# A change to a kernel

A Trainium2 kernel in raw Bass. Each change is traced through the code before it is run; then its result is given, and at the end why.

## The inputs

From the reference program:

~~~python
D_MODEL = 1024
BATCH = 1
SEQ = 256
DEPTH = 2
DA_HEADS = 4
DA_HEAD_DIM = 64
DA_QK_WIDTH = DA_HEADS * 2 * DA_HEAD_DIM
DA_WIDTH = DA_HEADS * 2 * DA_HEAD_DIM
MLA_HEADS = 8
MLA_Q_RANK = 256
MLA_KV_RANK = 128
MLA_NOPE = 64
MLA_ROPE = 32
MLA_V = 64
MLA_QK = MLA_NOPE + MLA_ROPE
MLA_WIDTH = MLA_HEADS * MLA_V
SSM_D_INNER = D_MODEL
SSM_HEAD_DIM = 64
SSM_HEADS = SSM_D_INNER // SSM_HEAD_DIM
SSM_GROUPS = 4
SSM_STATE = 128
SSM_CONV = 4
SSM_CHUNK = 128
SSM_CONV_DIM = SSM_D_INNER + 2 * SSM_GROUPS * SSM_STATE
FFN_DIM = 2816
FFN_CONV = 3
REL_BUCKETS = 32
REL_MAX_DIST = 128
ROPE_THETA = 10000.0
Q_BLOCK = 128
EPS = 1e-6
_IN_SIZES = (DA_QK_WIDTH, DA_QK_WIDTH, DA_WIDTH, MLA_Q_RANK, MLA_KV_RANK, MLA_ROPE,
             SSM_D_INNER, SSM_CONV_DIM, SSM_HEADS, 3 * D_MODEL)
IN_COLS = sum(_IN_SIZES)
_IN_OFFSETS = tuple(int(v) for v in np.cumsum(_IN_SIZES)[:-1])
f32 = jnp.float32
DEPTH_2 = 1
HEAD_DIM = 64
MIX_WIDTH = D_MODEL
A_WIDTH = A_HEADS * HEAD_DIM
def setup_inputs(seed=0):
    out = dict(first_inputs(seed))
    for name, value in second_inputs(seed + 1).items():
        if name != "x":
            out[name + "_2"] = value
    return out
def setup_inputs(seed=0):
    import zlib
    import numpy as np
    out = dict(_drawn_inputs(seed))
    spreads = {}
    factors = {'norm_mix': 3.187,
     'da_q_norm': 8.0,
     'da_k_norm': 5.042,
     'da_subln': 3.604,
     'mla_q_a_norm': 6.997,
     'mla_kv_a_norm': 5.219,
     'mla_q_norm': 5.474,
     'mla_k_norm': 8.0,
     'ssm_conv_b': 3.344,
     'ssm_norm': 2.969,
     'q_norm_g_2': 7.758,
     'k_norm_g_2': 4.533,
     'out_norm_a_g_2': 25.531,
     'out_norm_b_g_2': 25.237,
     'router_group_b_2': 33.344,
     'router_expert_b_2': 51.016,
     'final_norm_g_2': 7.548,
     'norm2_g_2': 8.0}
    for name, (base, spread) in spreads.items():
        noise = np.random.default_rng([zlib.crc32(name.encode()), seed]).standard_normal(out[name].shape)
        drawn = base * np.exp(spread * noise) if base else spread * noise
        out[name] = __import__('jax').numpy.asarray(drawn.astype(out[name].dtype))
    for name, factor in factors.items():
        out[name] = (out[name] * factor).astype(out[name].dtype)
    return out
~~~

## The kernel

This version passes the check below. Parts that the changes do not touch are left out, as marked.

~~~python
from contextlib import ExitStack
import numpy as np
import concourse.bass as bass
from concourse import mybir
F32 = mybir.dt.float32
I32 = mybir.dt.int32
ALU = mybir.AluOpType
ACT = mybir.ActivationFunctionType
AX = mybir.AxisListType.X
P = 128
D = 1024
SEQ = 256
T = SEQ // P
KT = D // P
DEPTH = 2
EPS = 1e-6
NEG = -1e30
DA_H, DA_D = 4, 64
# ... lines 19 to 21 left out
SM_H, SM_D, SM_G, SM_N = 16, 64, 4, 128
FFN = 2816
FT = FFN // P
BUCKETS, MAX_DIST = 32, 128
LAM_INIT = [0.8 - 0.6 * float(np.exp(-0.3 * l)) for l in range(DEPTH)]
C_Q, C_K, C_V, C_ML = 0, 512, 1024, 1536
ML_W = Q_RANK + KV_RANK + ML_R
# ... lines 29 to 32 left out
H2, D2 = 8, 64
GROUPS, EPG, DE = 4, 8, 512
EXPERTS = GROUPS * EPG
PAIRS, AT_ONCE = EXPERTS // 2, 2
CAP = P // AT_ONCE
OVER = SEQ * 2 // (CAP + 1)
# ... lines 39 to 50 left out
K_THC = K_LNC + 512
K_GRP = K_THC + 1
# ... lines 53 to 59 stand in the diff
    vectors = np.zeros((P, X_END), np.float32)
    for l in range(DEPTH):
        for at, x in ((V_FW, v["ffn_conv_w"][l]), (V_FB, v["ffn_conv_b"][l]), (V_ADA, v["ada_b"][l]), (V_NM, v["norm_mix"][l]),
                      (V_NF, v["norm_ffn"][l]), (V_SN, v["ssm_norm"][l]), (V_QA, v["mla_q_a_norm"][l]), (V_KVA, v["mla_kv_a_norm"][l]),
                      (V_SUB, v["da_subln"][l]), (V_SW, v["ssm_conv_w"][l]), (V_SB, v["ssm_conv_b"][l]),
# ... lines 65 to 71 stand in the diff
    table = np.asarray(v["rel_bias"], np.float32)
    shifted = np.concatenate([np.zeros((1, DA_H), np.float32), table[:-1]])
    vectors[:, X_TAB:X_END] = np.tile(np.concatenate([table, shifted], 1), (P // BUCKETS, 1))
    spread = np.concatenate([np.concatenate([np.asarray(v[name][l], np.float32).reshape(-1) for name in
                                             ("mla_q_norm", "mla_k_norm", "ssm_dt_bias", "ssm_a_log", "ssm_d", "da_lambda")])
                             for l in range(DEPTH)])[None]
    positions = np.asarray(v["positions"], np.int32).reshape(SEQ)
    places = np.zeros((P, SEQ + T + 64), np.int32)
# ... lines 80 to 86 stand in the diff
    k[:, K_ID:K_ID + P] = np.eye(P)
    k[:, K_TRI:K_TRI + P] = i[:, None] <= i[None, :]
# ... lines 89 to 92 left out
    k[:, K_INV:K_INV + 16] = np.float32(THETA) ** (-np.arange(0, ML_R, 2, dtype=np.float32) / np.float32(ML_R))
    half = BUCKETS // 2
# ... lines 95 to 127 left out
assert DEPTH == 2 and ADA_ORDER[-ADA_AHEAD:] == list(range(ADA_AHEAD))
# ... lines 129 to 132 left out
STATIC = PAIRS * PAIR_CHUNKS
# ... lines 134 to 139 stand in the diff
GROUPS_OF_LOAD = ((0, 1), (2, 3), (4, 5), ())
STEP_BUFFERS = 8
X_COLS, X_COLS2, X_C = 0, DEPTH * 384, DEPTH * 384 + W_END
X_TAB, X_END = X_C + KT, X_C + KT + 2 * DA_H
# ... lines 144 to 160 left out
LU = Use(LAYER_USES)
# ... lines 162 to 173 left out
def program(nc, a, consts, put_rows, out):
    ctx = ExitStack()
    with ctx:
        def sb(name, shape, dt=F32):
            return ctx.enter_context(nc.sbuf_tensor(name, [P] + shape, dt))[:]
        def sem(name):
            return ctx.enter_context(nc.semaphore(name))
        def bc(ap, axis, n):
            ap = ap.unsqueeze(axis)
            shape = list(ap.shape)
            shape[axis] = n
            return ap.to_broadcast(shape)
        def shaped(ap, *shape):
            if len(shape) == 1:
                return ap
            names = "abcd"[:len(shape)]
            return ap.rearrange(f"p ({' '.join(names)}) -> p {' '.join(names)}", **dict(zip(names, shape)))
        ring = sb("ring", [SLOTS, SLOT])
        xT = sb("xT", [KT, SEQ])
        hT = sb("hT", [KT, SEQ])
        kc = sb("kc", [K_END])
        ones = sb("ones", [P])
        epsc = sb("epsc", [2])
        cact = sb("cact", [KT])
        vectors = sb("vectors", [X_END])
        cols, cols2 = shaped(vectors[:, X_COLS:X_COLS2], DEPTH, 384), vectors[:, X_COLS2:X_C]
        rows = sb("rows", [DEPTH, R_END])
        biasm = sb("biasm", [DA_H, 384])
# ... lines 202 to 216 left out
        yT = sb("yT", [8, SEQ])
# ... lines 218 to 222 left out
        S = view(0, 1024)
# ... lines 224 to 254 left out
        sqx = view(8704, KT, SEQ)
# ... lines 256 to 270 left out
        places = sb("places", [SEQ + T + 64], I32)
# ... lines 272 to 289 left out
        S2 = [zb[:, i, :] for i in range(2)]
        PT2 = [shaped(yT[:, 4 * i:4 * i + 4, :].rearrange("p h n -> p (h n)"), 8, P) for i in range(2)]
# ... lines 292 to 294 left out
        rb2 = late[:, 416:452]
# ... lines 296 to 300 left out
        pmT = view(13824, 2, SEQ)
        h2t = shaped(zb.rearrange("p t n -> p (t n)"), T, D)
# ... lines 303 to 310 stand in the diff
        m1, m2, o1, o2nd, ev, vm = r(180, T), r(182, T), r(184, T, EPG), r(200, T, EPG), r(216, T, EPG), r(232, T)
        w1, w2, gate8, ssq = r(234, T), r(236, T), r(240, T, EPG), r(288, 2, T)
        sel8, sel = r(256, T, EPG), r(292, T, EXPERTS)
        spare = hT.rearrange("p k n -> p (k n)")
        h = lambda at, *shape: shaped(spare[:, at:at + int(np.prod(shape))], *shape)
# ... lines 316 to 321 left out
        nmx = sb("nmx", [8])
# ... lines 323 to 339 left out
        acc = [ctx.enter_context(nc.psum_tensor(f"acc{b}", [P, 1024], F32))[:] for b in range(2)]
        aux = ctx.enter_context(nc.psum_tensor("aux", [P, 1024], F32))[:]
        aux2 = ctx.enter_context(nc.psum_tensor("aux2", [P, 512], F32))[:]
# ... lines 343 to 358 left out
        x_sq, x_ss, x_rt, h_scaled, h_ready = (sem(n) for n in ("x_sq", "x_ss", "x_rt", "h_scaled", "h_ready"))
        x_new = sem("x_new")
# ... lines 361 to 365 left out
        s_full, s_max, p_exp, w_mix = (sem(n) for n in ("s_full", "s_max", "p_exp", "w_mix"))
        t_full, t_out, o_full, o_out = (sem(n) for n in ("t_full", "t_out", "o_full", "o_out"))
# ... lines 368 to 377 left out
        merged_b, merged = sem("merged_b"), sem("merged")
# ... lines 379 to 386 stand in the diff
        og_ready, pos_full, routed = sem("og_ready"), sem("pos_full"), sem("routed")
        pm_ready, gx_full, gx_out, pt_full, pt_out = (sem(n) for n in ("pm_ready", "gx_full", "gx_out", "pt_full", "pt_out"))
# ... lines 389 to 395 stand in the diff
            if name.startswith("dn"):
# ... lines 397 to 435 left out
        def _(sp):
            sp.dma_start(xin, a["x"].rearrange("b (t p) n -> p (b t) n", p=P)).then_inc(x_in, 16)
            sp.dma_start(kc[:, P:], consts[:, P:]).then_inc(kc_in, 16)
# ... lines 439 to 441 left out
            for i, (l, name) in enumerate(CHUNKS):
                s = i % SLOTS
                if i < SLOTS:
                    sp.wait_ge(*((part_ready, 3), (dn_done, 5), (part_ready, 4), (dn_done, 6))[i])
                else:
                    sp.wait_ge(*release_of(*CHUNKS[i - SLOTS]))
                if name == "ml":
                    dst = shaped(ring[:, s, 0:8 * (ML_W + SM_H)], 8, ML_W + SM_H)
                    w = a["w_in"][l:l + 1].rearrange("l (k p) n -> p (l k) n", p=P)
                    sp.dma_start(dst[:, :, 0:ML_W], w[:, :, C_ML:C_ML + ML_W]).then_inc(landed[s], 16)
                    sp.dma_start(dst[:, :, ML_W:], w[:, :, C_DT:C_DT + SM_H]).then_inc(landed[s], 16)
                elif name.startswith("up"):
                    n = int(name[2:])
                    w = a["ffn_w_up"][l:l + 1].rearrange("l (k p) (h n) -> p (l k) h n", p=P, h=2)
                    dst = shaped(ring[:, s, :], KT, 2, 256)
                    sp.dma_start(dst[:, :, 0, :], w[:, :, 0, 256 * n:256 * n + 256]).then_inc(landed[s], 16)
                    sp.dma_start(dst[:, :, 1, :], w[:, :, 1, 256 * n:256 * n + 256]).then_inc(landed[s], 16)
                else:
                    at = 0
                    for src, size, k in layer_source(name, l):
                        sp.dma_start(shaped(ring[:, s, at:at + size], k, size // k), src).then_inc(landed[s], 16)
# ... lines 463 to 466 left out
            def expert_load(n):
                c = n % PAIR_CHUNKS
                expert = n // PAIR_CHUNKS * AT_ONCE + c % AT_ONCE
                sp.dma_start(slots8[n % W_SLOTS], expert_source(expert, c // AT_ONCE)).then_inc(expert_in[n % W_SLOTS], 16)
            def mid_done(name, pieces):
                sp.wait_ge(acc_full[MU.buf[name]], MU.full[name] + pieces)
            sp.wait_ge(*release_of(DEPTH - 1, "bc1"))
# ... lines 474 to 480 stand in the diff
                if i < SLOTS:
                    sp.wait_ge(*release_of(*CHUNKS[i - SLOTS]))
# ... lines 483 to 495 left out
            sp.wait_ge(t2_out, 6)
            expert_load(3)
            sp.wait_ge(oT_out, 2)
# ... lines 499 to 504 left out
            for n in range(W_SLOTS, STATIC):
                sp.wait_ge(spent, n - W_SLOTS + 1)
                expert_load(n)
            sp.wait_ge(routed, 1)
            trips = sp.value_load(meta[0:1, 0:1], min_val=1, max_val=OVER)
            with sp.Fori(0, trips) as i:
                expert = sp.value_load(meta[0:1, bass.ds(i + 1, 1)], min_val=0, max_val=EXPERTS - 1)
                for c in range(LOOP_CHUNKS):
# ... lines 513 to 518 stand in the diff
                for src, dst in ins_outs:
                    n = src.shape[0]
                    last = pe.transpose(dst, src, ident[0:n, 0:n])
                last.then_inc(signal, 1)
# ... lines 523 to 528 left out
            def norm_sum(before, squared=sqx):
                for k in range(KT):
                    if k % 2 == 0:
                        pe.wait_ge(x_sq, 2 * before + k // 2 + 1)
                    mm = pe.matmul(aux2[:, 0:SEQ], ones, squared[:, k, :], start=(k == 0), stop=(k == KT - 1))
                mm.then_inc(x_ss, 1)
            def ada_sum(i, signal, value):
                pe.wait_ge(signal, value)
                part = partial_of(i)
# ... lines 538 to 552 left out
            for i in range(ADA_AHEAD):
# ... lines 554 to 559 left out
                if i == 3:
                    pe.drain().then_inc(early_full, 1)
# ... lines 562 to 567 left out
            for l in range(DEPTH):
# ... lines 569 to 800 left out
                for half in range(2):
                    pe.wait_ge(merged, 2 * l + half + 1)
# ... lines 803 to 818 left out
                for i in range(6):
# ... lines 820 to 824 left out
                    for k, f in order:
                        dst = (acc[LU.buf["dn0"]], aux)[f // 4][:, SEQ * (f % 4):SEQ * (f % 4) + SEQ]
# ... lines 827 to 839 left out
            def mid_token_chunk(name, width, between=None):
# ... lines 841 to 843 left out
                for t in range(T):
                    for k in range(KT):
                        if name == MID_CHUNKS[0] and t == 0:
                            wait_tile(1, k)
                        mm = pe.matmul(acc[b][:, 512 * t:512 * t + width], hT[:, k, P * t:P * t + P], w[:, k, :],
                                       start=(k == 0), stop=(k == KT - 1))
                    mm.then_inc(acc_full[b], 1)
# ... lines 851 to 857 stand in the diff
            mid_token_chunk("m_kva", 256)
# ... lines 859 to 868 left out
            def scores(u):
                t, first, b = u // 2 % 2, 2 * (u % 2), 1 - u % 2
                for i in range(2):
                    for m in range(2):
# ... lines 873 to 879 stand in the diff
                else:
                    pe.wait_ge(b2_n, 1)
                j0, src = 2 * (n % 2), (qb2, kb2)[n // 2]
                transposes([(src[:, t, P * (j0 + j):P * (j0 + j) + P], pmod[:, SEQ * j + P * t:SEQ * j + P * t + P])
# ... lines 884 to 892 left out
            for u in range(8):
                if u < 7:
# ... lines 895 to 922 stand in the diff
            for half in range(2):
                pe.wait_ge(oT_out, half + 1)
                for j in range(4):
                    for k in range(4 * half, 4 * half + 4):
                        mm = pe.matmul(acc[b][:, SEQ * j:SEQ * j + SEQ], w[:, k, P * j:P * j + P], hT[:, k, :],
                                       start=(k == 0 and j % 2 == 0), stop=(k == KT - 1), skip_group_check=True)
                    if half:
                        mm.then_inc(acc_full[b], 1)
            w, b = shaped(mid_arrived("m_wo1"), KT, 512), MU.buf["m_wo1"]
            for j in range(4):
                for k in range(KT):
                    mm = pe.matmul(acc[b][:, SEQ * j:SEQ * j + SEQ], w[:, k, P * j:P * j + P], hT[:, k, :],
# ... lines 935 to 941 stand in the diff
                        wait_tile(2, k)
                    mm = pe.matmul(pmod[:, 128 + 36 * t:128 + 36 * (t + 1)], hT[:, k, P * t:P * t + P], rwt[:, k, :],
# ... lines 944 to 977 left out
            def down(c0, full_of, each=AT_ONCE, step=1):
# ... lines 979 to 981 left out
                for k in range(4):
                    for n in range(2):
                        for e in range(each):
                            w = shaped(slots8[(c0 + e) % W_SLOTS], 4, D)
                            mm = pe.matmul(aux[rows_ * e:rows_ * e + rows_, 512 * n:512 * n + 512], heT[:, k, rows_ * e:rows_ * e + rows_],
                                           w[:, k, 512 * n:512 * n + 512], start=(k == 0), stop=(k == 3))
# ... lines 988 to 1000 stand in the diff
                b, c0 = q % 2, PAIR_CHUNKS * q
                pe.wait_ge(gx_out, q + 1)
                hidden(c0, b, acc[b][:, 0:512], static_in)
# ... lines 1004 to 1008 left out
                hidden(c0 + AT_ONCE, b, acc[b][:, 512:1024], static_in)
# ... lines 1010 to 1016 stand in the diff
                if q < PAIRS - 1:
                    pe.wait_ge(pt_out, q + 1)
# ... lines 1019 to 1025 stand in the diff
            scatter(0, 1)
            pe.wait_ge(routed, 1)
            trips = pe.value_load(meta[0:1, 0:1], min_val=1, max_val=OVER)
            with pe.Fori(0, trips) as i:
                def loop_in(n):
                    s = n % W_SLOTS
                    pe.wait_ge(expert_in[s], i * 16 + (EXPERT_BASE[s] + 16 * (n // W_SLOTS + 1)))
                pe.wait_ge(pm_ready, i + (PAIRS + 1))
# ... lines 1034 to 1040 stand in the diff
                turn()
                pe.wait_ge(he_out, i + (PAIRS + 1))
                down(STATIC + 2, loop_in, 1, LOOP_STEP - 2)
# ... lines 1044 to 1055 stand in the diff
            copy = lambda dst, src: act.activation(dst, src, ACT.Copy)
            act.dma_start(kc[:, 0:P], consts[:, 0:P]).then_inc(x_in, 16)
            act.dma_start(places, a["places"]).then_inc(places_in, 16)
            act.dma_start(vectors, a["vectors"]).then_inc(vectors_in, 16)
            act.dma_start(rows.rearrange("p l n -> p (l n)"), a["spread"].to_broadcast([P, DEPTH * R_END])).then_inc(rows_in, 16)
            act.wait_ge(vectors_in, 16)
            act.activation(cact, vectors[:, X_C:X_C + KT], ACT.Silu).then_inc(c_silu, 1)
            for t in range(T):
                act.wait_ge(pro_t, t + 1)
                copy(xT[:, :, P * t:P * t + P], shaped(aux, KT, P)).then_inc(pro_e, 1)
            act.drain().then_inc(x_new, 4)
            def squares(before, squared=sqx):
                for i in range(4):
                    act.wait_ge(x_new, 2 * before + i + 1)
                    act.activation(squared[:, 2 * i:2 * i + 2, :], xT[:, 2 * i:2 * i + 2, :], ACT.Square).then_inc(x_sq, 1)
            def root(dst, src, n, signal):
                act.activation(dst, src, ACT.Sqrt, bias=epsc[:, 0:1], scale=1.0 / n).then_inc(*signal)
# ... lines 1073 to 1075 left out
            for g in range(STEP_GROUPS):
                act.wait_ge(bias_full, 2 * g + 2)
                copy(bias1[:, g, :] if g < 4 else bias0[:, g - 4, :], acc[1][:, 512 * (g % 2):512 * (g % 2) + 512]).then_inc(bias_out, 1)
            act.drain().then_inc(acc_free[1], 1)
            for l in range(DEPTH):
# ... lines 1081 to 1090 left out
                def gate(name, first, last):
                    n, c = {"a": 0, "b": 1, "c": 1}[name[1]], int(name[2])
                    for j in range(first, last):
                        src = full(name, j | 1)
# ... lines 1095 to 1097 left out
                def exps(n, blocks):
                    act.wait_ge(s_max, l * 6 + n + 1)
                    for i, s in enumerate(blocks):
                        last = act.activation(s, s, ACT.Exp, bias=nmx[:, i:i + 1], accum_out=psums[:, i:i + 1])
                    last.then_inc(p_exp, 1)
# ... lines 1103 to 1122 left out
                for i, name in enumerate(("q", "k")):
                    for t in range(T):
                        src = full(name, t)[:, 512 * t:512 * t + 512]
# ... lines 1126 to 1194 left out
                for n in range(3):
                    t, h0, nh, nk = [(0, 0, 8, 1), (1, 0, 4, 2), (1, 4, 4, 2)][n]
                    exps(3 + n, [S[:, P * nk * i:P * nk * (i + 1)] for i in range(nh)])
                    for u in range(T):
                        if n < 2:
                            src = full(f"z{n}", u)[:, 512 * u:512 * u + 512]
# ... lines 1201 to 1226 left out
                def squares_y(part):
                    t = part and 1
                    act.wait_ge(y_gated, 3 * l + part + 1)
                    for g in ((0, 1, 2, 3), (0, 1), (2, 3))[part]:
                        act.activation((th, sqy)[t][:, 256 * g:256 * g + 256], y[:, t, 256 * g:256 * g + 256], ACT.Square,
                                       accum_out=ss[:, SM_G * t + g:SM_G * t + g + 1])
                    act.drain()
# ... lines 1234 to 1247 left out
                copy(stT, aux).then_inc(st_out, 1)
# ... lines 1249 to 1271 left out
                squares(4 * l + 4)
# ... lines 1273 to 1279 stand in the diff
            def mid_full(name, piece):
                act.wait_ge(acc_full[MU.buf[name]], MU.full[name] + piece + 1)
                return acc[MU.buf[name]]
            for t in range(T):
                src = mid_full("m_qa", t)[:, 512 * t:512 * t + 512]
                copy(qa2[:, t, :], src)
                last = act.activation(sqa2[:, t, :], src, ACT.Square)
            last.then_inc(acc_free[MU.buf["m_qa"]], 1)
            for t in range(T):
                src = mid_full("m_kva", t)[:, 512 * t:512 * t + 256]
# ... lines 1290 to 1302 left out
            copy(qTa2.rearrange("p h n -> p (h n)"), aux).then_inc(t2_out, 1)
            copy(vb2[:, 0, :], mid_full("m_vb", 0)[:, 0:512])
            act.wait_ge(t2, 2)
            copy(kTa2.rearrange("p h n -> p (h n)"), aux[:, 0:512]).then_inc(t2_out, 1)
            copy(vb2[:, 1, :], mid_full("m_vb", 1)[:, 512:1024]).then_inc(acc_free[MU.buf["m_vb"]], 1)
            def squares_out(n):
                act.wait_ge(on_full, n + 1)
                for t in range(T):
# ... lines 1311 to 1325 stand in the diff
            squares_out(1)
# ... lines 1327 to 1332 stand in the diff
            act.wait_ge(lg_sub, 1)
# ... lines 1334 to 1336 left out
            def take_gathered(b, bank, n):
                act.wait_ge(gx_full, n)
                copy(xg[:, b], shaped(acc[bank], KT, P)).then_inc(gx_out, 1)
                act.wait_ge(pt_full, n)
                copy(pmT[:, b], pmod[:, 256:256 + SEQ]).then_inc(pt_out, 1)
            def silu(b, whole):
                act.wait_ge(spent, whole)
                act.activation(hs, acc[b][:, 0:DE], ACT.Silu).then_inc(g_silu, 1)
            def turn_back(n):
                act.wait_ge(he_t, n)
                copy(heT, shaped(aux2, 4, P)).then_inc(he_out, 1)
            def take_down(whole):
                act.wait_ge(spent, whole)
                copy(ygs, aux).then_inc(yg_out, 1)
# ... lines 1351 to 1358 left out
            trips = act.value_load(meta[0:1, 0:1], min_val=1, max_val=OVER)
            with act.Fori(0, trips) as i:
                take_gathered(0, 1, i + (PAIRS + 1))
# ... lines 1362 to 1375 stand in the diff
            pool.memset(tab, 0.0)
            pool.memset(cwide, 0.0)
            pool.memset(epsc[:, 0:1], EPS)
            pool.memset(epsc[:, 1:2], 1.0).then_inc(fill, 1)
        @block.vector
        def _(dve):
            D_ = dve.drain
            tt, ts, stt = dve.tensor_tensor, dve.tensor_scalar, dve.scalar_tensor_tensor
# ... lines 1384 to 1392 left out
            def angles():
# ... lines 1394 to 1409 left out
                half = 3.1415925
# ... lines 1411 to 1417 left out
                ts(turns, turns, half, -half, ALU.min, ALU.max).then_inc(rope_ang, 1)
# ... lines 1419 to 1426 left out
            def ada_partial(i, before, slot, landed_value):
# ... lines 1428 to 1430 left out
                w, part = shaped(ring[:, slot, :], KT, 512), partial_of(i)
# ... lines 1432 to 1456 left out
            for l in range(DEPTH):
# ... lines 1458 to 1728 left out
                for i in range(2):
                    part, total = (gates[:, n, 4 * i:4 * i + 4, :].rearrange("p k n -> p (k n)") for n in (1, 0))
                    stt(part, part, 1.0, full(f"bc{i}", 3), ALU.add, ALU.mult).then_inc(*free(f"bc{i}"))
                    D_()
                    tt(total, total, part, ALU.add).then_inc(merged, 1)
# ... lines 1734 to 1772 left out
            def norm_x(n, gain):
                dve.wait_ge(x_rt, 2 * DEPTH + n)
                dve.reciprocal(rstd, rstd)
                D_()
# ... lines 1777 to 1783 stand in the diff
            dve.tensor_reduce(ss[:, 0:16], sqa2.rearrange("p t (h d) -> p (t h) d", d=D2), AX, ALU.add)
            dve.tensor_reduce(ss[:, 16:20], sqk2.rearrange("p t (h d) -> p (t h) d", d=D2), AX, ALU.add).then_inc(a2_ss, 1)
            dve.wait_ge(a2_rt, 1)
            dve.reciprocal(rs[:, 0:20], rs[:, 0:20])
            D_()
            qh, kh = qa2.rearrange("p t (h d) -> p (t h) d", d=D2), ka2.rearrange("p t (h d) -> p (t h) d", d=D2)
# ... lines 1790 to 1801 left out
            for i in range(2):
                for t in range(T):
                    dve.tensor_copy(kd2[:, t, :, i, :], shaped(ka2[:, t, :], 2, D2))
# ... lines 1805 to 1808 left out
            rope2(kb2, H2, K_LC, K_LS)
# ... lines 1810 to 1819 stand in the diff
                D_()
                for t in range(T):
                    last = ts(o2[n][:, t, :], o2[n][:, t, :], ssq[:, n, t:t + 1], None, ALU.mult)
                last.then_inc(on_n, 1)
            def output_T(n):
                dve.wait_ge(oT_t, n + 1)
                gain = cols2[:, (W_OA, W_OB)[n]:(W_OA, W_OB)[n] + 4]
                tt(hT[:, 4 * n:4 * n + 4, :], shaped((aux, acc[0])[n], 4, SEQ), bc(gain, 2, SEQ), ALU.mult).then_inc(oT_out, 1)
            def take_linear(n):
                dve.wait_ge(t2, 3 + n)
                j0, dst = 2 * (n % 2), (qTb2, kTb2)[n // 2]
# ... lines 1831 to 1851 stand in the diff
            D_().then_inc(on_full, 1)
# ... lines 1853 to 1856 left out
            for i in range(2):
                name = f"m_wo{i}"
                for j in (0, 2):
# ... lines 1860 to 1866 stand in the diff
                tt(dst, x, bc(best, 2, n), ALU.is_equal)
                D_()
                tt(ev[:, :, 0:n], dst, bc(kc[:, K_TIE:K_TIE + n], 1, T), ALU.mult)
                D_()
                dve.tensor_reduce(vm, ev[:, :, 0:n], AX, ALU.max)
# ... lines 1872 to 1878 left out
            tt(ge, lg[:, :, 0:GROUPS], bc(gm, 2, GROUPS), ALU.subtract).then_inc(lg_sub, 1)
# ... lines 1880 to 1955 left out
            def times_up(b, whole, n):
                dve.wait_ge(spent, whole)
# ... lines 1958 to 1975 stand in the diff
                    match_pair(q + 2)
            dve.wait_ge(pt_full, PAIRS)
            trips = dve.value_load(meta[0:1, 0:1], min_val=1, max_val=OVER)
            with dve.Fori(0, trips) as i:
# ... lines 1980 to 1983 left out
                dve.wait_ge(pt_full, i + PAIRS)
                whole = lambda x: x[:, 0].rearrange("p t e c -> p t (e c)")
# ... lines 1986 to 2000 stand in the diff
    import concourse.bacc as _bacc
# ... lines 2002 to 2016 left out
~~~

## The check

Each version is built for the chip and then run in the instruction-level simulator with its race detector on. The run must end, and the outputs must be finite and agree with the reference within bounds. A version can fail by a data race, a semaphore race, a deadlock, NaN or inf, wrong values, a read of memory that it has not written, or a refusal by the build. The simulator fills memory that was never written with NaN and refuses most reads of bytes that still belong to an earlier tile.

## Change 1, to the kernel above

~~~diff
--- before.py
+++ after.py
@@ -53,7 +53,7 @@
 K_END = K_GRP + 4
 V_FW, V_FB, V_ADA, V_NM, V_NF, V_SN, V_QA, V_KVA, V_SUB = 0, 132, 176, 224, 232, 240, 248, 250, 251
 V_SW, V_SB, V_DQ, V_DK, V_END = 256, 320, 336, 337, 338
-W_N1, W_OA, W_OB, W_N2, W_FN, W_END = 0, 8, 12, 16, 24, 32
+W_N1, W_OA, W_OB, W_N2, W_END = 0, 8, 12, 16, 24
 R_MQ, R_MK, R_DTB, R_AL, R_SD, R_LP, R_END = 0, 96, 192, 208, 224, 240, 496
 def packed_inputs(v):
     columns = lambda x: np.asarray(x, np.float32).reshape(-1, P).T
@@ -65,7 +65,7 @@
                       (V_DQ, np.tile(v["da_q_norm"][l], 2)), (V_DK, np.tile(v["da_k_norm"][l], 2))):
             x = columns(x)
             vectors[:, X_COLS + 384 * l + at:X_COLS + 384 * l + at + x.shape[1]] = x
-    for at, name in ((W_N1, "norm1_g_2"), (W_OA, "out_norm_a_g_2"), (W_OB, "out_norm_b_g_2"), (W_N2, "norm2_g_2"), (W_FN, "final_norm_g_2")):
+    for at, name in ((W_N1, "norm1_g_2"), (W_OA, "out_norm_a_g_2"), (W_OB, "out_norm_b_g_2"), (W_N2, "norm2_g_2")):
         x = columns(v[name])
         vectors[:, X_COLS2 + at:X_COLS2 + at + x.shape[1]] = x
     vectors[:, X_C:X_C + KT] = columns(v["c"])
@@ -80,7 +80,8 @@
     places[:, 0:SEQ] = positions[None]
     places[:, SEQ:SEQ + T] = positions.reshape(T, P).T
     places[:, SEQ + T:] = np.repeat(positions.reshape(T, 4, 32).transpose(1, 0, 2).reshape(4, 64), 32, 0)
-    return {"vectors": vectors, "spread": np.ascontiguousarray(spread), "places": places}
+    last_gain = np.asarray(v["final_norm_g_2"], np.float32).reshape(1, D)
+    return {"vectors": vectors, "spread": np.ascontiguousarray(spread), "places": places, "last_gain": last_gain}
 def shape_constants():
     k = np.zeros((P, K_END), np.float32)
     i = np.arange(P)
@@ -134,6 +135,7 @@
 LOOP_CHUNKS, LOOP_STEP = 3, 8
 assert STATIC % W_SLOTS == 0 and LOOP_STEP == W_SLOTS
 TWO_DMAS = ("ml", "uqkv", *(f"up{i}" for i in range(11)))
+UNITS = 6 * DEPTH
 CHUNKS = [(l, name) for l in range(DEPTH) for name in LAYER_CHUNKS if l + 1 < DEPTH or name not in [f"ada{i}" for i in range(ADA_AHEAD)]]
 STEP_PIECES = [(1, i, 4, 256) for i in range(0, 32, 4)] + [(0, i, 8, 128) for i in range(0, 32, 8)]
 STEP_GROUPS = len(STEP_PIECES) // 2
@@ -303,8 +305,10 @@
         xg = shaped(yT.rearrange("p h n -> p (h n)"), 2, KT, P)
         ygs = late[:, 1024:2048]
         fin = zb
+        x_tok = shaped(xT.rearrange("p k n -> p (k n)"), T, D)
+        last_gain = biasm.rearrange("p h n -> p (h n)")[:, 0:D]
         sqx2 = shaped(zb.rearrange("p t n -> p (t n)"), KT, SEQ)
-        sqx3 = yT
+        sqx3 = shaped(yT.rearrange("p k n -> p (k n)"), T, D)
         r = lambda at, *shape: shaped(late[:, 512 + at:512 + at + int(np.prod(shape))], *shape)
         lg, og, gv, gm = r(0, T, 36), r(72, T, GROUPS), r(80, T, GROUPS), r(88, T)
         ge, gp, em, ei = r(90, T, GROUPS), r(98, T), r(100, T, GROUPS, EPG), r(164, T, EPG)
@@ -379,8 +383,6 @@
         u_tap, u_silu, act_ready = (sem(n) for n in ("u_tap", "u_silu", "act_ready"))
         late_in, a2_n, b2_n, t2, t2_out = (sem(n) for n in ("late_in", "a2_n", "b2_n", "t2", "t2_out"))
         a2_ss, a2_rt = sem("a2_ss"), sem("a2_rt")
-        s2_full, s2_max, p2_exp, t3_full, t3_out, o2_full, o2_out = (
-            sem(n) for n in ("s2_full", "s2_max", "p2_exp", "t3_full", "t3_out", "o2_full", "o2_out"))
         on_full, on_rt, on_n, oT_t, oT_out = (sem(n) for n in ("on_full", "on_rt", "on_n", "oT_t", "oT_out"))
         h2_t, h2_out, lg_full, lg_sub, lg_exp, top_sub, top_exp = (
             sem(n) for n in ("h2_t", "h2_out", "lg_full", "lg_sub", "lg_exp", "top_sub", "top_exp"))
@@ -389,7 +391,7 @@
         spent, g_silu, he_ready, he_t, he_out = (sem(n) for n in ("spent", "g_silu", "he_ready", "he_t", "he_out"))
         expert_in = [sem(f"expert_in{s}") if n is None else landed[n] for s, n in enumerate(RING_OF)]
         yg_out, sc_full, x_added = sem("yg_out"), sem("sc_full"), sem("x_added")
-        f_t, f_out, stored = sem("f_t"), sem("f_out"), sem("stored")
+        tok_t, tok_out, x_last, fin_ready, stored = (sem(n) for n in ("tok_t", "tok_out", "x_last", "fin_ready", "stored"))
         shaped_kv = lambda ap: ap.rearrange("p t (h n) -> p t h n", h=ML_H)
         block = ctx.enter_context(nc.Block())
         def release_of(l, name):
@@ -474,7 +476,7 @@
             sp.dma_start(rwt[:, :, 0:GROUPS], a["router_group_w_2"].rearrange("l (k p) n -> p (l k) n", p=P)).then_inc(late_in, 16)
             sp.dma_start(rwt[:, :, GROUPS:], a["router_expert_w_2"].rearrange("l (k p) n -> p (l k) n", p=P)).then_inc(late_in, 16)
             for dst, name in ((qn2, "q_norm_g_2"), (kn2, "k_norm_g_2"), (rb2[:, 0:GROUPS], "router_group_b_2"),
-                              (rb2[:, GROUPS:], "router_expert_b_2")):
+                              (rb2[:, GROUPS:], "router_expert_b_2"), (last_gain, "last_gain")):
                 sp.dma_start(dst, a[name].to_broadcast([P, dst.shape[1]])).then_inc(late_in, 16)
             for i, name in enumerate(MID_CHUNKS):
                 s = MID_RING["mid", name][0]
@@ -513,6 +515,10 @@
                     sp.wait_ge(spent, i * LOOP_STEP + (STATIC + c - W_SLOTS + 1))
                     s = (STATIC + c) % W_SLOTS
                     sp.dma_start(slots8[s], expert_source(expert, c)).then_inc(expert_in[s], 16)
+            for half in range(2):
+                sp.wait_ge(fin_ready, half + 1)
+                sp.dma_start(out[0, 0:P, 512 * half:512 * half + 512], fin[:, 0, 512 * half:512 * half + 512]).then_inc(stored, 16)
+            sp.wait_ge(stored, 16 * 4)
         @block.tensor
         def _(pe):
             def transposes(ins_outs, signal):
@@ -851,7 +857,7 @@
                     if between and t == 0:
                         between()
             def sum_squares(n):
-                norm_sum(4 * DEPTH + 2 * (n - 1), (sqx, sqx2, sqx3)[n - 1])
+                norm_sum(4 * DEPTH + 2 * (n - 1), (sqx, sqx2)[n - 1])
             def wait_tile(n, k):
                 pe.wait_ge(h_ready, 2 * KT * DEPTH + KT * (n - 1) + k + 1)
             mid_token_chunk("m_qa", 512)
@@ -873,7 +879,7 @@
                         q, k = (qTa2, kTa2[64 * m:64 * m + 64, u % 2, :]) if u < 4 else (qTb2, kTb2[64 * m:64 * m + 64, first + i, :])
                         mm = pe.matmul(acc[b][:, 512 * m + SEQ * i:512 * m + SEQ * i + SEQ],
                                        q[64 * m:64 * m + 64, first + i, P * t:P * t + P], k, start=True, stop=True)
-                mm.then_inc(s2_full, 1)
+                mm.then_inc(s_full, 1)
             def linear_transposes(n):
                 if n:
                     pe.wait_ge(t2_out, 2 + n)
@@ -895,28 +901,28 @@
                     if u == 0:
                         pe.wait_ge(acc_free[0], MU.turn["m_vb"] + 1)
                     else:
-                        pe.wait_ge(p2_exp, u)
+                        pe.wait_ge(p_exp, UNITS + u)
                     if u == 3:
                         pe.wait_ge(t2_out, 6)
                     scores(u + 1)
-                pe.wait_ge(p2_exp, u + 1)
+                pe.wait_ge(p_exp, UNITS + u + 1)
                 if u:
-                    pe.wait_ge(t3_out, 2 * u)
+                    pe.wait_ge(t_out, UNITS + 2 * u)
                 for m in range(2):
-                    transposes([(S2[u % 2][:, P * i:P * i + P], aux[:, P * i:P * i + P]) for i in range(4 * m, 4 * m + 4)], t3_full)
+                    transposes([(S2[u % 2][:, P * i:P * i + P], aux[:, P * i:P * i + P]) for i in range(4 * m, 4 * m + 4)], t_full)
                 if u < 3:
                     linear_transposes(u + 1)
                 if u:
-                    pe.wait_ge(o2_out, u)
+                    pe.wait_ge(o_out, UNITS + u)
                 for m in range(2):
-                    pe.wait_ge(t3_out, 2 * u + m + 1)
+                    pe.wait_ge(t_out, UNITS + 2 * u + m + 1)
                     for i in range(2):
                         head = 4 * (u % 2) + 2 * i + m
                         for k in range(T):
                             v = va2[:, k, D2 * (head // 4):D2 * (head // 4 + 1)] if u < 4 else vb2[:, k, D2 * head:D2 * head + D2]
                             mm = pe.matmul(aux2[:, D2 * (2 * i + m):D2 * (2 * i + m + 1)], PT2[u % 2][:, 2 * (2 * m + i) + k, :], v,
                                            start=(k == 0), stop=(k == T - 1))
-                mm.then_inc(o2_full, 1)
+                mm.then_inc(o_full, 1)
             outputs_transposes(0)
             outputs_transposes(1)
             w, b = shaped(mid_arrived("m_wo0"), KT, 512), MU.buf["m_wo0"]
@@ -935,7 +941,9 @@
                                    start=(k == 0), stop=(k == KT - 1))
                 mm.then_inc(acc_full[b], 1)
             sum_squares(2)
-            pe.wait_ge(late_in, 16 * 6)
+            for t in range(T):
+                transposes([(xT[:, k, P * t:P * t + P], acc[1 - t][:, P * k:P * k + P]) for k in range(KT)], tok_t)
+            pe.wait_ge(late_in, 16 * 7)
             for t in range(T):
                 for k in range(KT):
                     if t == 0:
@@ -988,13 +996,15 @@
                             if k == 3 and n == 1:
                                 mm.then_inc(spent, step)
             def scatter(bank, b):
-                for k in range(KT):
-                    mm = pe.matmul((acc[bank], aux)[k // 4][:, SEQ * (k % 4):SEQ * (k % 4) + SEQ], ygs[:, P * k:P * k + P], pmT[:, b, :],
-                                   start=True, stop=True)
-                mm.then_inc(sc_full, 1)
+                for t in range(T):
+                    for n in range(2):
+                        mm = pe.matmul((acc[bank], aux)[t][:, 512 * n:512 * n + 512], pmT[:, b, P * t:P * t + P], ygs[:, 512 * n:512 * n + 512],
+                                       start=True, stop=True)
+                    mm.then_inc(sc_full, 1)
             def static_in(n):
                 pe.wait_ge(expert_in[n % W_SLOTS], EXPERT_BASE[n % W_SLOTS] + 16 * (n // W_SLOTS + 1))
             pe.wait_ge(pm_ready, 1)
+            pe.wait_ge(tok_out, T)
             gather(0, 0)
             SPLIT = 5
             for q in range(PAIRS):
@@ -1010,7 +1020,7 @@
                 if q < PAIRS - 1:
                     pe.wait_ge(pm_ready, q + 2)
                     if q:
-                        pe.wait_ge(x_added, q)
+                        pe.wait_ge(x_added, 2 * q)
                     gather(1 - b, 1 - b, 0, SPLIT)
                 pe.wait_ge(he_ready, q + 1)
                 turn()
@@ -1019,7 +1029,7 @@
                     gather(1 - b, 1 - b, SPLIT, KT)
                 pe.wait_ge(he_out, q + 1)
                 if q:
-                    pe.wait_ge(x_added, q)
+                    pe.wait_ge(x_added, 2 * q)
                 down(c0 + 2 * AT_ONCE, static_in)
             pe.wait_ge(yg_out, PAIRS)
             pe.wait_ge(pt_out, PAIRS)
@@ -1034,7 +1044,7 @@
                 pe.wait_ge(he_ready, i + PAIRS)
                 gather(1, 0)
                 pe.wait_ge(gx_out, i + (PAIRS + 1))
-                pe.wait_ge(x_added, i + PAIRS)
+                pe.wait_ge(x_added, i * 2 + 2 * PAIRS)
                 hidden(STATIC, 0, acc[0][:, 0:512], loop_in, 1)
                 hidden(STATIC + 1, 0, acc[0][:, 512:1024], loop_in, 1)
                 pe.wait_ge(he_ready, i + (PAIRS + 1))
@@ -1044,12 +1054,6 @@
                 pe.wait_ge(yg_out, i + (PAIRS + 1))
                 pe.wait_ge(pt_out, i + (PAIRS + 1))
                 scatter(0, 0)
-            sum_squares(3)
-            wait_tile(3, KT - 1)
-            for t in range(T):
-                if t:
-                    pe.wait_ge(f_out, t)
-                transposes([(hT[:, k, P * t:P * t + P], aux[:, P * k:P * k + P]) for k in range(KT)], f_t)
         @block.scalar
         def _(act_):
             act = act_
@@ -1273,7 +1277,7 @@
                 act.wait_ge(x_ss, 2 * l + 3)
                 root(rstd, aux2[:, 0:SEQ], D, (x_rt, 1))
             def square_x(n):
-                squares(4 * DEPTH + 2 * (n - 1), (sqx, sqx2, sqx3)[n - 1])
+                squares(4 * DEPTH + 2 * (n - 1), (sqx, sqx2)[n - 1])
             def root_x(n):
                 act.wait_ge(x_ss, 2 * DEPTH + n)
                 root(rstd, aux2[:, 0:SEQ], D, (x_rt, 1))
@@ -1311,15 +1315,15 @@
                     act.activation(sqo[:, t, :], o2[n][:, t, :], ACT.Square, accum_out=ssq[:, n, t:t + 1])
                 act.drain()
             for u in range(8):
-                act.wait_ge(s2_max, u + 1)
+                act.wait_ge(s_max, UNITS + u + 1)
                 for i in range(4):
                     s = S2[u % 2][:, SEQ * i:SEQ * i + SEQ]
                     last = act.activation(s, acc[1 - u % 2][:, SEQ * i:SEQ * i + SEQ] if u < 4 else s, ACT.Exp,
                                           bias=nmx[:, 4 * (u % 2) + i:4 * (u % 2) + i + 1], accum_out=psums[:, 4 * (u % 2) + i:4 * (u % 2) + i + 1])
-                last.then_inc(p2_exp, 1)
+                last.then_inc(p_exp, 1)
                 for m in range(2):
-                    act.wait_ge(t3_full, 2 * u + m + 1)
-                    copy(PT2[u % 2][:, 4 * m:4 * m + 4, :], shaped(aux[:, 512 * m:512 * m + 512], 4, P)).then_inc(t3_out, 1)
+                    act.wait_ge(t_full, UNITS + 2 * u + m + 1)
+                    copy(PT2[u % 2][:, 4 * m:4 * m + 4, :], shaped(aux[:, 512 * m:512 * m + 512], 4, P)).then_inc(t_out, 1)
                 if u == 5:
                     squares_out(0)
             root(ssq[:, 0, :], ssq[:, 0, :], 512, (on_rt, 1))
@@ -1327,6 +1331,10 @@
             root(ssq[:, 1, :], ssq[:, 1, :], 512, (on_rt, 1))
             square_x(2)
             root_x(2)
+            act.wait_ge(h_ready, 2 * KT * DEPTH + 2 * KT)
+            act.wait_ge(tok_t, T)
+            for t in range(T):
+                copy(x_tok[:, t, :], acc[1 - t]).then_inc(tok_out, 1)
             for t in range(T):
                 act.wait_ge(h2_t, t + 1)
                 copy(shaped(h2t[:, t, :], KT, P), aux.rearrange("p (m k) -> p k m", k=KT)).then_inc(h2_out, 1)
@@ -1362,14 +1370,15 @@
                 silu(0, i * LOOP_STEP + (STATIC + 1))
                 turn_back(i + (PAIRS + 1))
                 take_down(i * LOOP_STEP + (STATIC + LOOP_STEP))
-            square_x(3)
-            root_x(3)
+            act.activation(ssq[:, 1, 0:1], epsc[:, 0:1], ACT.Sqrt)
             for t in range(T):
-                act.wait_ge(f_t, t + 1)
-                copy(fin[:, t, :], aux).then_inc(f_out, 1)
-                act.wait_ge(f_out, t + 1)
-                act.dma_start(out[0, P * t:P * t + P, :], fin[:, t, :]).then_inc(stored, 16)
-            act.wait_ge(stored, 16 * T)
+                act.wait_ge(x_last, t + 1)
+                act.activation(sqx3[:, t, :], x_tok[:, t, :], ACT.Square, accum_out=ssq[:, 0, t:t + 1])
+                act.drain()
+                root(ssq[:, 0, t:t + 1], ssq[:, 0, t:t + 1], D, (x_rt, 1))
+            for half in range(2):
+                act.wait_ge(fin_ready, 3 + half)
+                act.dma_start(out[0, P:2 * P, 512 * half:512 * half + 512], fin[:, 1, 512 * half:512 * half + 512]).then_inc(stored, 16)
         @block.gpsimd
         def _(pool):
             pool.memset(ones, 1.0)
@@ -1777,7 +1786,7 @@
                 for k in range(KT):
                     stt(hT[:, k, :], xT[:, k, :], gain[:, k:k + 1], rstd, ALU.mult, ALU.mult).then_inc(h_ready, 1)
             norm_x(1, cols2[:, W_N1:W_OA])
-            dve.wait_ge(late_in, 16 * 6)
+            dve.wait_ge(late_in, 16 * 7)
             ts(qn2, qn2, D2 ** -0.5, None, ALU.mult)
             for name in ("m_qa", "m_kva"):
                 dve.wait_ge(acc_free[MU.buf[name]], MU.turn[name] + 1)
@@ -1810,10 +1819,10 @@
             D_().then_inc(b2_n, 1)
             def take_output(u):
                 t, n = u // 2 % 2, u // 4
-                dve.wait_ge(o2_full, u + 1)
+                dve.wait_ge(o_full, UNITS + u + 1)
                 dst = o2[n][:, t, 256 * (u % 2):256 * (u % 2) + 256].rearrange("p (i m d) -> p i m d", i=2, m=2)
                 r = rps[:, 4 * (u % 2):4 * (u % 2) + 4].rearrange("p (m i) -> p i m", m=2)
-                tt(dst, shaped(aux2[:, 0:256], 2, 2, D2), bc(r, 3, D2), ALU.mult).then_inc(o2_out, 1)
+                tt(dst, shaped(aux2[:, 0:256], 2, 2, D2), bc(r, 3, D2), ALU.mult).then_inc(o_out, 1)
             def norm_output(n):
                 dve.wait_ge(on_rt, n + 1)
                 dve.reciprocal(ssq[:, n, :], ssq[:, n, :])
@@ -1831,21 +1840,21 @@
                 dve.tensor_copy(dst[:, j0:j0 + 2, :], shaped(pmod, 2, SEQ)).then_inc(t2_out, 1)
             for u in range(8):
                 b, t = u % 2, u // 2 % 2
-                dve.wait_ge(s2_full, u + 1)
+                dve.wait_ge(s_full, UNITS + u + 1)
                 src = shaped(acc[1 - b], 4, SEQ)
                 if u >= 4:
                     dst = shaped(S2[b], 4, SEQ)
                     tt(dst, src, bc(kc[:, K_LNC + SEQ * t:K_LNC + SEQ * (t + 1)], 1, 4), ALU.add)
                     D_()
                     src = dst
-                dve.tensor_reduce(nmx[:, 4 * b:4 * b + 4], src, AX, ALU.max, negate=True).then_inc(s2_max, 1)
+                dve.tensor_reduce(nmx[:, 4 * b:4 * b + 4], src, AX, ALU.max, negate=True).then_inc(s_max, 1)
                 if u:
                     take_output(u - 1)
                 if u < 4:
                     take_linear(u)
                 if u == 4:
                     D_().then_inc(on_full, 1)
-                dve.wait_ge(p2_exp, u + 1)
+                dve.wait_ge(p_exp, UNITS + u + 1)
                 dve.reciprocal(rps[:, 4 * b:4 * b + 4], psums[:, 4 * b:4 * b + 4])
                 D_()
             take_output(7)
@@ -1860,7 +1869,7 @@
                     dve.wait_ge(acc_full[MU.buf[name]], MU.full[name] + j + 2)
                     part = xT[:, 4 * i + j:4 * i + j + 2, :].rearrange("p k n -> p (k n)")
                     tt(part, part, acc[MU.buf[name]][:, SEQ * j:SEQ * j + 2 * SEQ], ALU.add).then_inc(x_new, 1)
-            norm_x(2, cols2[:, W_N2:W_FN])
+            norm_x(2, cols2[:, W_N2:W_END])
             def first_of(dst, x, best, n):
                 dve.tensor_reduce(best, x, AX, ALU.max)
                 D_()
@@ -1958,18 +1967,16 @@
                 dve.wait_ge(g_silu, n)
                 tt(shaped(he, 4, P), hs.rearrange("p (m k) -> p k m", k=4), acc[b][:, DE:2 * DE].rearrange("p (m k) -> p k m", k=4),
                    ALU.mult).then_inc(he_ready, 1)
-            def add_scattered(bank, n):
-                dve.wait_ge(sc_full, n)
-                for i in range(2):
-                    part = xT[:, 4 * i:4 * i + 4, :].rearrange("p k n -> p (k n)")
-                    last = tt(part, part, (acc[bank], aux)[i], ALU.add)
-                last.then_inc(x_added, 1)
+            def add_scattered(bank, n, signal):
+                for t in range(T):
+                    dve.wait_ge(sc_full, n * 2 - 1 + t)
+                    tt(x_tok[:, t, :], x_tok[:, t, :], (acc[bank], aux)[t], ALU.add).then_inc(signal, 1)
             match_pair(0)
             match_pair(1)
             overflow_table()
             for q in range(PAIRS):
                 if q:
-                    add_scattered(1 - q % 2, q)
+                    add_scattered(1 - q % 2, q, x_added)
                 times_up(q % 2, PAIR_CHUNKS * q + 2 * AT_ONCE, q + 1)
                 if q + 2 < PAIRS:
                     dve.wait_ge(pt_full, q + 1)
@@ -1986,15 +1993,21 @@
                 tt(whole(pm), bc(kc[:, K_IOTA:K_IOTA + P], 1, T), pslr.to_broadcast([P, T, P]), ALU.is_equal)
                 D_()
                 tt(whole(pw), whole(pm), gq.to_broadcast([P, T, P]), ALU.mult).then_inc(pm_ready, 1)
-                add_scattered(0, i + PAIRS)
+                add_scattered(0, i + PAIRS, x_added)
                 times_up(0, i * LOOP_STEP + (STATIC + 2), i + (PAIRS + 1))
-            add_scattered(0, trips + PAIRS)
-            D_().then_inc(x_new, 4)
-            norm_x(3, cols2[:, W_FN:W_END])
+            add_scattered(0, trips + PAIRS, x_last)
+            for t in range(T):
+                dve.wait_ge(x_rt, 2 * DEPTH + 2 + t + 1)
+                dve.reciprocal(ssq[:, 0, t:t + 1], ssq[:, 0, t:t + 1])
+                D_()
+                for half in range(2):
+                    at = 512 * half
+                    stt(fin[:, t, at:at + 512], x_tok[:, t, at:at + 512], ssq[:, 0, t:t + 1], last_gain[:, at:at + 512],
+                        ALU.mult, ALU.mult).then_inc(fin_ready, 1)
 ARGS = [
     "x", "vectors", "spread", "places", "ada_w", "w_in", "mla_w_uq", "mla_w_ukv", "w_branch_a", "w_branch_b", "w_branch_c", "w_out",
     "ffn_w_up", "ffn_w_down", "w_in_2", "q_norm_g_2", "k_norm_g_2", "w_out_2",
-    "router_group_w_2", "router_group_b_2", "router_expert_w_2", "router_expert_b_2", "w_gate_2", "w_up_2", "w_down_2",
+    "router_group_w_2", "router_group_b_2", "router_expert_w_2", "router_expert_b_2", "last_gain", "w_gate_2", "w_up_2", "w_down_2",
 ]
 def kernel(**inputs):
     import numpy as _np
~~~

### Trace

1. The hunks in order.
 - `W_FN` goes, `W_END` becomes 24, and `X_C` shifts with it.
 - The `final_norm_g_2` column goes; `packed_inputs` gains a `last_gain` row [1, 1024].
 - `UNITS = 6 * DEPTH` = 12.
 - Views: `x_tok` over `xT`, `last_gain` over `biasm`, and `sqx3` over `yT` as [T, D].
 - Semaphores: the `s2_*`, `t3_*`, `o2_*` family goes; `f_t`, `f_out` become `tok_t`, `tok_out`, `x_last`, `fin_ready`.
 - SP: one more late DMA, two stores and the final wait.
 - PE: renamed waits with offsets, token transposes into `acc`, a transposed `scatter`, `x_added` doubled, tail removed.
 - ACT: copies into `x_tok`, a new tail.
 - DVE: `late_in` at 7, per-token adds, a new final norm. `ARGS` gains a name.

2. Vector layout. `norm_x(2, cols2[:, W_N2:W_END])` takes columns 16 to 24, eight gains for KT = 8. `X_C` is computed from `W_END`, and both the host write and the Silu read use `X_C`. The layout agrees.

3. Late DMAs. Two `rwt` loads plus five row loads give 7, or 112. PE and DVE both wait `16 * 7`. `dst.shape[1]` is 1024 for the new row, and the host array is [1, D], so the broadcast fits. `biasm` has 4 * 384 = 1536 columns, so 0:1024 lies inside.

4. Could the load of `last_gain` overwrite a bias still wanted? SP first waits `release_of(DEPTH - 1, "bc1")`. The printed `stt(... full(f"bc{i}", 3) ...).then_inc(*free(f"bc{i}"))` belongs to the merge of layer 1, after its attention. The second part adds `kc[:, K_LNC...]`, not `biasm`. The bias add itself and any other view over `biasm` are left out, and no printed line uses it later.

5. Reused attention semaphores. ACT waits `s_max` at `l * 6 + n + 1` with n up to 5, and raises `p_exp` once per `exps`, so 12 of each precede the second part. Unit 0 waits s_max 13, unit 7 waits 20; PE waits p_exp 12 + u for u = 1 to 6, then 12 + u + 1. These counts agree. For `t_full`, `t_out`, `o_full` and `o_out` the layer increments are left out; one per unit would give 12, since eight 128-column blocks fill `aux` once. Within the part, t waits run 12 + 2u + m + 1: 13, 14 for u = 0 and 27, 28 for u = 7, against two increments a unit. `o_full` runs 13 to 20. No printed line contradicts the base.

6. Are the token transposes safe on their source and target? PE issues them after `sum_squares(2)`, whose `norm_sum` waits x_sq for all four pieces. ACT raised each after its `x_new` wait, and DVE raised x_new on `tt(part, part, acc[...])`. Thus all four adds have written `xT` and finished reading both `acc` buffers. Each target `acc[1 - t]` takes eight 128x128 fp32 blocks, four per 2 KiB bank, and nothing accumulates there.

7. Is `xT` overwritten too early through `x_tok`? Its readers are ACT's squares, PE's transposes and DVE's `norm_x(2)`. ACT waits `h_ready` at 32 + 16 = 48; `wait_tile(2, 7)` gives the same 32 + 8 + 8 = 48, the last multiply. It also waits `tok_t` at 2, both transpose groups complete. Its own squares were finished before PE's sum. All three are covered. No cycle either: neither event needs a later ACT instruction, as root_x(2) precedes these waits.

8. When are `acc[0]` and `acc[1]` reused? `pe.wait_ge(tok_out, T)` stands before `gather(0, 0)`. Any uses in the left-out lines between that lie behind `h2_out` are covered; ACT raises that after the two copies on its strict FIFO queue. The `x_tok` bytes reach DVE through tok_out, then PE, then `sc_full`.

9. New scatter. Stationary `pmT[:, b, P*t:P*t+P]` is [128 slots, 128 tokens], moving `ygs[:, 512n:...]` is [128 slots, 512], output [128 tokens, 512], exactly one bank. The sum runs over slots as before, so the result is the old one transposed, matching `x_tok[:, t, :]`. Each start=True fills its own bank.

10. Counts of `sc_full` and `x_added`, PAIRS = 16. Add n = 1 waits 1 and 2; n = 8 waits 15 and 16. The static scatters reach 32. The first dynamic trip uses n = 16, waiting 31, 32 in bank 0, matching `scatter(0, 1)`. Static x_added reaches 30; that trip makes 32, and PE waits `i * 2 + 2 * PAIRS` = 32. For trip 1 it waits 34, reached by the second add. The last add uses trips + 16: with trips = 1, sc_full 33 and 34, from the loop's scatter. In the static loop, q = 1 waits x_added 2 and q = 15 waits 30, both halves of the earlier add.

11. Does the early first signal create a bank conflict? DVE reads `acc[bank]` (t = 0) while PE still writes `aux`, a separate tensor of two whole banks. PE's next write to either waits the doubled count before gather into that `acc`, before `down`, or before `hidden` in the loop. The loop's `gather(1, 0)` targets acc[1], while the pending add is in acc[0]. No conflict.

12. Same-engine read after write on `x_tok`: add n+1 reads what add n wrote. PE waited for x_added 2n before `down`, and the following scatter raises the sc_full that add n+1 waits for. That confirms completion, also across loop trips and for the final add.

13. ACT tail. `sqx3` overwrites `xg`, whose PE readers precede the scatter, and x_last follows sc_full. `ssq` sits at late 800 to 804, clear of `sel` (804 on), `sel8` and `ygs` (1024 on). The dummy Sqrt writes ssq[:, 1, 0:1], last needed by `norm_output(1)`. `act.drain()` separates the accumulator write from `root`. Then `x_rt` reaches 4 + 2 + 1 and 4 + 2 + 2, DVE's waits.

14. DVE tail. The reciprocal is drained before `stt` takes ssq as a per-partition scalar. Product x * rstd * gain uses token rows and a gain broadcast over partitions, right for this layout. `fin` is `zb`; `h2t` there was last read by PE's gather, earlier than sc_full. DVE's inputs all start at partition 0.

15. Stores. fin_ready 1 and 2 feed SP with t = 0 halves, 3 and 4 feed ACT with t = 1 halves. Four DMAs give 64, and SP waits `16 * 4`, the full total. Four [128, 512] pieces cover the output once.

16. Removed blocks. `sum_squares(3)`, `square_x(3)`, `root_x(3)`, `norm_x(3)`, the extra `x_new` increments and the `f_*` waits go together; no printed wait remains on any of them.

17. Weighing. The riskiest access is ACT's overwrite of `xT` through `x_tok`, closed by `act.wait_ge(h_ready, 2 * KT * DEPTH + 2 * KT)` with `act.wait_ge(tok_t, T)`. What remains is the unprinted base of the t and o counts and the life of `biasm`; neither shows a fault. The forecast is a pass.

Verdict before the run: it passes the check (chance of passing: 85 in 100).

### Result

The version passed the check. It also gave the right result on a Trainium2 chip.

## Why change 1 passed

A near version failed with a data race:

~~~text
RaceCondition: Single-core race (core 0)
WRITE(xT) without proper synchronization with prior op READ(xT) which is PE instruction #3393, but this WRITE is only synchronized with PE instructions through #3392.
Prior Instruction I-4425 :  PE Matmult out=[dt.float32@acc0_set:[[1024, 128], [1, 128]]] in=[dt.float32@kc_set:[[1601, 128], [1, 128]], dt.float32@xT_set+128:[[2048, 128], [1, 128]]] start_tensor_calc=True stop_tensor_calc=True is_transpose=True tile_size=(128, 128) tile_position=(0, 0) 
[cut]
~~~

From that version to this one:

~~~diff
--- before.py
+++ after.py
@@ -1333,6 +1333,6 @@
             root_x(2)
             act.wait_ge(h_ready, 2 * KT * DEPTH + 2 * KT)
+            act.wait_ge(tok_t, T)
             for t in range(T):
-                act.wait_ge(tok_t, t + 1)
                 copy(x_tok[:, t, :], acc[1 - t]).then_inc(tok_out, 1)
             for t in range(T):
~~~

The easiest place to break was ACT's overwrite of `xT` through `x_tok`. `x_tok` is `xT` flattened and re-cut as [T, D]. Its row t = 0 is therefore columns 0 to 1023, which are blocks k = 0 to 3 of `xT` with all 256 tokens. Row t = 1 is k = 4 to 7. PE's second transpose group reads `xT[:, k, P * t:P * t + P]` for t = 1, tokens 128 to 255 of every k, so ACT's first copy hits bytes that PE's second group still needs.

`act.wait_ge(tok_t, T)` ahead of both copies keeps it right: both groups have then completed. The near version waited `tok_t, t + 1`, so its first copy needed only group 0.

Its message fits. The unsynchronised reader, PE #3393, reads `xT_set+128` into `acc0`. That is t = 1, k = 0, with target `acc[1 - t]`. The write was ordered only through #3392, the end of group 0. The message does not print the writer; it is very likely the t = 0 copy. The `h_ready` wait stood in both versions and covers DVE's reads, not these transposes.

The deciding rule comes from the code's aliasing and the message: a write through a re-cut view must wait for every reader of the bytes it covers.

The trace in hindsight. Step 7 decided it: it asked whether `xT` is overwritten too early and closed PE's reads with `tok_t` at 2, "both transpose groups complete". It did not spell out that row 0 of `x_tok` covers tokens 128 to 255 of k = 0 to 3, which is why a count of 1 is too few. Steps 4, 5 and 8 leaned on left-out lines: other uses of `biasm`, the layer increments of the t and o semaphores, and any uses of `acc` before the gather. The pass and the correct run on a chip leave no sign of a fault in any of them.

To carry over. When a buffer is rewritten in place through a view that cuts it differently, work out which old blocks each new row covers, and make the first write wait for the last reader of those blocks, not for the reader with the same index.
